# A change to a kernel

A Trainium2 kernel in Tile. Each change is traced through the code before it is run; then its result is given, and at the end why.

## The inputs

From the reference program:

~~~python
D_MODEL = 1024
BATCH = 1
SEQ = 512
DEPTH = 1
CONF_DIM = D_MODEL
CONF_KERNEL = 31
SSM_EXPAND = 2
SSM_INNER = SSM_EXPAND * D_MODEL
SSM_HEAD_DIM = 64
SSM_HEADS = SSM_INNER // SSM_HEAD_DIM
SSM_GROUPS = 4
SSM_STATE = 128
SSM_CONV = 5
SSM_CHUNK = 128
SSM_CONV_CH = SSM_INNER + 2 * SSM_GROUPS * SSM_STATE
IN_SPLITS = (2 * CONF_DIM, SSM_INNER, SSM_INNER, SSM_GROUPS * SSM_STATE,
             SSM_GROUPS * SSM_STATE, SSM_HEADS, SSM_HEADS, D_MODEL, D_MODEL)
IN_COLS = sum(IN_SPLITS)
N_EXPERTS = 32
TOP_K = 4
D_FF = D_MODEL
SWIGLU_ALPHA = 1.702
SWIGLU_LIMIT = 7.0
MOE_BLOCK = 128
EPS = 1e-6
kernel_name = "hybrid_conformer_ssd_moe_encoder"
~~~

The reference program's inputs, by name, type and shape:

~~~text
x: float32 [1, 512, 1024]
c: float32 [1, 1024]
ada_w: float32 [1, 1024, 6144]
ada_b: float32 [1, 6144]
norm_mix_g: float32 [1, 1024]
w_in: float32 [1, 1024, 9280]
conf_dw_w: float32 [1, 31, 1024]
conf_dw_b: float32 [1, 1024]
conf_ln_g: float32 [1, 1024]
conf_ln_b: float32 [1, 1024]
conf_out_w: float32 [1, 1024, 1024]
conf_out_b: float32 [1, 1024]
ssm_conv_w: float32 [1, 5, 3072]
ssm_conv_b: float32 [1, 3072]
dt_bias_f: float32 [1, 32]
dt_bias_b: float32 [1, 32]
a_log_f: float32 [1, 32]
a_log_b: float32 [1, 32]
ssm_d: float32 [1, 32]
ssm_norm_g: float32 [1, 2048]
ssm_out_w: float32 [1, 2048, 1024]
w_o: float32 [1, 1024, 1024]
norm_ffn_g: float32 [1, 1024]
router_w: float32 [1, 1024, 32]
router_b: float32 [1, 32]
w_gu: float32 [1, 32, 1024, 2048]
b_gu: float32 [1, 32, 2048]
w_down: float32 [1, 32, 1024, 1024]
b_down: float32 [1, 32, 1024]
final_ada_w: float32 [1024, 2048]
final_ada_b: float32 [2048]
final_norm_g: float32 [1024]
~~~

## The kernel

This version passes the check below. Parts that the changes do not touch are left out, as marked.

~~~python
import math
from contextlib import ExitStack
import concourse.bass as bass
import concourse.tile as tile
from concourse import mybir
from concourse._compat import with_exitstack
F32 = mybir.dt.float32
F32R = mybir.dt.float32r
BF16 = mybir.dt.bfloat16
I32 = mybir.dt.int32
U32 = mybir.dt.uint32
AF = mybir.ActivationFunctionType
ALU = mybir.AluOpType
PSUM = bass.MemoryType.PSUM
DRAM = bass.MemoryType.DRAM
P = 128
T = 512
NT = T // P
D = 1024
KT = D // P
HEADS = 32
HD = 64
NG = 4
HG = HEADS // NG
CONF_K = 31
SSM_K = 5
NE = 32
TOPK = 4
DFF = 1024
EPS = 1e-6
ALPHA = 1.702
LIMIT = 7.0
C_CONF_A, C_CONF_G, C_Z, C_XS, C_B, C_C, C_DT, C_GC, C_GS = (
    0, 1024, 2048, 4096, 6144, 6656, 7168, 7232, 8256)
@with_exitstack
def encoder_layer_kernel(ctx: ExitStack, tc: tile.TileContext, a, out):
    nc = tc.nc
    V, S, G, PE = nc.vector, nc.scalar, nc.gpsimd, nc.tensor
    const = ctx.enter_context(tc.tile_pool(name="const", bufs=1))
    dram = ctx.enter_context(tc.tile_pool(name="dram", bufs=1, space=DRAM))
    def rows_to_all(ap):
        n = ap.shape[-1]
        return bass.AP(tensor=ap.tensor, offset=ap.offset, ap=[[0, P], [1, n]])
    ones = const.tile([P, P], F32, name="ones")
    V.memset(ones, 1.0)
    ident = const.tile([P, P], F32, name="ident")
    upper = const.tile([P, P], F32, name="upper")
    lower = const.tile([P, P], F32, name="lower")
    G.affine_select(out=upper, in_=ones, pattern=[[1, P]], base=0, channel_multiplier=-1,
                    compare_op=ALU.is_ge, fill=0.0)
    G.affine_select(out=lower, in_=ones, pattern=[[-1, P]], base=0, channel_multiplier=1,
                    compare_op=ALU.is_ge, fill=0.0)
    V.tensor_mul(ident, upper, lower)
    mhalf = const.tile([P, NT], F32, name="mhalf")
    V.memset(mhalf, -0.5)
    sel = const.tile([2 * HEADS, HEADS], F32R, name="sel")
    V.tensor_add(sel, ident[:2 * HEADS, :HEADS], ident[:2 * HEADS, HEADS:2 * HEADS])
    selw = const.tile([P, HEADS], F32, name="selw")
# ... lines 59 to 62 left out
    dconst = dense.enter_context(tc.tile_pool(name="dconst", bufs=1))
    onesd = dconst.tile([P, P], F32, name="onesd")
    V.memset(onesd, 1.0 / D)
    ps = dense.enter_context(tc.tile_pool(name="ps", bufs=1, space=PSUM, reuse_waits="tile"))
    wp = dense.enter_context(tc.tile_pool(name="wp", bufs=1, reuse_waits="tile"))
    sb = dense.enter_context(tc.tile_pool(name="sb", bufs=1, reuse_waits="tile"))
    sb1 = dense.enter_context(tc.tile_pool(name="sb1", bufs=1, reuse_waits="tile"))
    sb0 = start.enter_context(tc.tile_pool(name="sb0", bufs=1, reuse_waits="tile", side="right"))
    def bank(tag, name, shape=(P, T)):
        bufs = {"mm": 3, "arg": 1, "cv": 1, "ss": 3}[tag]
        return ps.tile(list(shape), F32, tag=tag, bufs=bufs, name=name)
    NWRAW, NWS = 2, 3
    nsplit = [0]
    def wload(src, dims, name):
        raw = wp.tile([P] + dims, F32, tag="raw", bufs=NWRAW, name=name + "_raw")
        nc.sync.dma_start(raw, src)
        return raw, dims, name
    def wsplit(loaded):
        raw, dims, name = loaded
        hi = wp.tile([P] + dims, F32R, tag="hi", bufs=NWS, name=name + "_hi")
        lo = wp.tile([P] + dims, F32R, tag="lo", bufs=NWS, name=name + "_lo")
        S.copy(hi, raw)
        nsplit[0] += 1
        (G if nsplit[0] % 2 == 0 else V).tensor_sub(lo, raw, hi.bitcast(F32))
        return hi, lo
# ... lines 88 to 90 left out
    def group_tiles(g):
        return ([("B", g), ("C", g)] + [("X", 4 * g + j) for j in range(4)] + [("Z", 4 * g + j) for j in range(4)])
# ... lines 93 to 95 left out
    def weave(x, y):
        out_, x, y = [], list(x), list(y)
        while x or y:
            if x:
                out_.append(x.pop(0))
            if y:
                out_.append(y.pop(0))
        return out_
# ... lines 104 to 107 left out
        tiles = group_tiles(g)
# ... lines 109 to 113 left out
    def src_of(t):
        kind, i = t
        if kind == "co":
            return w_co[:, :, i * P:(i + 1) * P], [KT, P]
        if kind in ("so", "sp"):
            return w_so[:, 0 if kind == "so" else 1, :, i * P:(i + 1) * P], [KT, P]
        if kind == "dt":
            return w_in[:, :, C_DT:C_DT + 2 * HEADS], [KT, 2 * HEADS]
        c0 = {"a": C_CONF_A, "g": C_CONF_G, "X": C_XS, "Z": C_Z, "B": C_B, "C": C_C, "gc": C_GC, "gs": C_GS}[kind]
        return w_in[:, :, c0 + i * P:c0 + (i + 1) * P], [KT, P]
    loaded, parts, halves, ypart, hpart = {}, {}, {}, {}, {}
    def do_load(n):
        if n < len(seq) and n not in loaded and n not in parts:
            src, dims = src_of(seq[n])
            loaded[n] = wload(src, dims, f"w{seq[n][0]}{seq[n][1]}")
    def do_split(n):
        if n < len(seq) and n not in parts:
            parts[n] = wsplit(loaded.pop(n))
    cin = sb0.tile([KT, P], F32, name="cin")
    nc.sync.dma_start(cin, a["c"][0].rearrange("(k p) -> k p", p=P))
    xt = sb0.tile([P, NT, D], F32, name="xt")
    ada_w, ada_b = a["ada_w"][0], a["ada_b"][0]
    prm0 = sb0.tile([3 * KT, P], F32, name="prm0")
# ... lines 137 to 141 left out
    for q in range(2):
        for h in range(2):
            for k in range(KT):
                raw = sb0.tile([P, T], F32, tag="araw", bufs=8, name=f"ada{q}{h}_{k}")
# ... lines 146 to 150 left out
    cact = sb0.tile([KT, P], F32, name="cact")
    S.activation(cact, cin, AF.Tanh, scale=0.5)
# ... lines 153 to 157 left out
    cT = const.tile([P, KT], F32, name="cT")
    V.tensor_copy(cT, pc[:, :KT])
    pm0 = dconst.tile([P, 3 * KT], F32, name="pm0")
    V.tensor_copy(pm0, pc[:, 32:56])
    V.tensor_scalar(pm0[:, 2 * KT:], pm0[:, 2 * KT:], 1.0, None, ALU.add)
    ssq = sb0.tile([P, NT], F32, name="ssq")
    rstd = sb0.tile([P, NT], F32, name="rstd")
    junk = sb0.tile([P, D], F32, name="junk")
    for tt in range(NT):
        S.activation(junk, xt[:, tt, :], AF.Square, accum_out=ssq[:, tt:tt + 1])
    S.activation(rstd, ssq, AF.Copy, bias=EPS, scale=1.0 / D)
# ... lines 169 to 172 left out
    for k in range(KT):
        pt = bank("mm", f"xT{k}")
        for tt in range(NT):
            PE.transpose(pt[:, tt * P:(tt + 1) * P], xt[:, tt, k * P:(k + 1) * P], ident)
        xT = sb0.tile([P, T], F32, name=f"xTs{k}")
# ... lines 178 to 181 left out
    uh = [sb.tile([P, T], F32R, tag="U", bufs=16, name=f"uh{k}") for k in range(KT)]
    ul = [sb.tile([P, T], F32R, tag="U", bufs=16, name=f"ul{k}") for k in range(KT)]
    KH = KT // 2
    def u_half(q):
        accs = [sb0.tile([P, T], F32, tag="acc", bufs=4, name=f"acc{q}{h}") for h in range(2)]
# ... lines 187 to 194 left out
        sh1 = const.tile([P, KH], F32, name=f"sh1{q}")
        sg1 = const.tile([P, KH], F32, name=f"sg1{q}")
# ... lines 197 to 206 left out
    def product_part(n, ks, pt):
        t = seq[n]
        hi, lo = parts[n]
        if t[0] == "dt":
            pt = pt[:2 * HEADS]
        for k in ks:
            rh, rl = (hpart[k] if t[0] == "co" else ypart[k] if t[0] == "so" else ypart[KT + k] if t[0] == "sp"
                      else (uh[k], ul[k]))
            PE.matmul(pt, hi[:, k, :], rh, start=(k == 0 and t[0] != "sp"), stop=False)
            PE.matmul(pt, hi[:, k, :], rl, start=False, stop=False)
            PE.matmul(pt, lo[:, k, :], rh, start=False, stop=(k == KT - 1 and t[0] != "so"))
        return pt
# ... lines 219 to 226 left out
    prm1 = sb0.tile([NP1, D], F32, name="prm1")
# ... lines 228 to 230 left out
    prm2 = sb0.tile([6, 3072], F32, name="prm2")
    nc.gpsimd.dma_start(prm2[0:5, :], a["ssm_conv_w"][0])
    nc.gpsimd.dma_start(prm2[5:6, :], a["ssm_conv_b"][0][None, :])
    prm3 = sb0.tile([16, P], F32, name="prm3")
    nc.gpsimd.dma_start(prm3, a["ssm_norm_g"][0].rearrange("(k p) -> k p", p=P))
    dtb = dconst.tile([P, 2, HEADS], F32, name="dtb")
    alog = dconst.tile([P, 2, HEADS], F32, name="alog")
    drow = dconst.tile([P, HEADS], F32, name="drow")
# ... lines 239 to 243 left out
    c2 = dconst.tile([P, 24, 6], F32, name="c2")
# ... lines 245 to 248 left out
    ssm_ng = dconst.tile([P, 16], F32, name="ssm_ng")
    S.copy(ssm_ng, pp[:, 160:176])
    pp = bank("ss", "pp1")
    c1 = dconst.tile([P, KT, NP1], F32, name="c1")
# ... lines 253 to 259 left out
    sbs = mixer.enter_context(tc.tile_pool(name="sbs", bufs=1, reuse_waits="tile", side="right"))
    shared = {"th", "HC", "m1", "lnsum", "lnmu", "araw", "adacc"}
    HCB, DMB = 8, 3
    def w512(tag, bufs, name, dt_=F32):
        return (sb1 if tag in shared else sbs).tile([P, T], dt_, tag=tag, bufs=bufs, name=name)
    def small(name, tag=None):
        return sbs.tile([P, NT, 2, HEADS], F32, tag=tag or name, bufs=2 if tag else 1, name=name)
    def bc4(t):
        return t[:, None].to_broadcast([P, NT, 2, HEADS])
    aneg = sbs.tile([P, 2, HEADS], F32, name="aneg")
    dt, dta, cdec, eA, wst, ddt = (small(n) for n in ("dt", "dta", "cdec", "eA", "wst", "ddt"))
    rsrc = [sbs.tile([64, T], F32, name=f"rsrc{d}") for d in range(2)]
    rcol = [sbs.tile([P, T], F32R, name=f"rcol{d}") for d in range(2)]
    rrow = [[sbs.tile([P, 4, P], F32R, name=f"rrow{j}{d}") for d in range(2)] for j in range(2)]
# ... lines 274 to 325 left out
    def conv5(ps_in, ct):
        acc = w512("cv5", 2, f"v{ct}")
        S.activation(acc, ps_in, AF.Identity, scale=c2[:, ct, 2:3], bias=c2[:, ct, 5:6])
        for k in (0, 1, 3, 4):
            s = k - SSM_K // 2
            lo_, hi_ = max(0, -s), T - max(0, s)
            V.scalar_tensor_tensor(acc[:, lo_:hi_], ps_in[:, lo_ + s:hi_ + s], c2[:, ct, k:k + 1],
                                   acc[:, lo_:hi_], ALU.mult, ALU.add)
        return acc
    def silu2(dst, half):
        t = w512("th", 2, "th")
        S.activation(t, half, AF.Tanh)
        V.scalar_tensor_tensor(dst, t, 1.0, half, ALU.add, ALU.mult)
    def transposes(src, name):
        pt = bank("mm", name)
        for c in range(NT):
            PE.transpose(pt[:, c * P:(c + 1) * P], src[:, c * P:(c + 1) * P], ident)
        return pt, pt.rearrange("p (c n) -> p c n", c=NT)
    grp, gates, merged, tl = {}, {}, [], {}
    hcs, m1s = {}, {}
    m1_d = dram.tile([KT, P, T], F32, name="m1_d")
    gs_d = dram.tile([KT, P, T], F32, name="gs_d")
    ysT_d = dram.tile([16, P, T], F32, name="ysT_d")
    def group(g):
        if g not in grp:
            grp[g] = dict(
                bT=w512("bT", 2, f"bT{g}"), cT=w512("cT", 2, f"cT{g}"),
                btm=sbs.tile([P, NT, P], F32, tag="btm", bufs=2, name=f"btm{g}"),
                x=sbs.tile([P, NT, T], F32, tag="XZ", bufs=3, name=f"xtm{g}"))
        return grp[g]
    def post(t, pt):
        kind, i = t
# ... lines 358 to 365 left out
        elif kind in ("B", "C"):
# ... lines 367 to 382 left out
        elif kind == "Z":
# ... lines 384 to 387 left out
            if j == 0:
                g["z"] = sbs.tile([P, NT, T], F32, tag="XZ", bufs=3, name=f"z{i // 4}")
# ... lines 390 to 415 left out
        elif kind == "co":
# ... lines 417 to 421 left out
            h_, l_ = (tl["mg"].tile([P, T], F32R, tag="Y", bufs=16, name=f"m{j}{i}") for j in "hl")
# ... lines 423 to 426 left out
    def head8(t, c, d, h0):
        return t[:, c, d, h0:h0 + HG, None].to_broadcast([P, HG, HD])
    def v8(t):
        return t.rearrange("p (h e) -> p h e", h=HG)
    def ssd(g):
# ... lines 432 to 434 left out
        H = {}
        todo = [(0, 0), (1, 3), (0, 1), (1, 2), (0, 2), (1, 1)]
        prev = {0: None, 1: None}
        def weighted(d, c):
            xw = w512("xw", 2, f"xw{g}{d}{c}")
            G.tensor_mul(v8(xw), v8(xtm[:, c, :]), head8(wst, c, d, h0))
            return xw
# ... lines 442 to 462 left out
        def args(c, half):
# ... lines 464 to 477 left out
            dm = sbs.tile([P, 4, P], F32, tag="dm", bufs=DMB, name=f"dm{g}{c}{half}")
# ... lines 479 to 485 left out
        def begin(c):
            cs = slice(c * P, (c + 1) * P)
            pcb = bank("ss", f"cb{g}{c}")
            PE.matmul(pcb[:, :P], bT[:, cs], cTt[:, cs], start=True, stop=True)
            cb = sbs.tile([P, P], F32, tag="cb", bufs=2, name=f"cb{g}{c}")
            S.copy(cb, pcb[:, :P])
            cbd = sbs.tile([P, 1], F32, tag="cbd", bufs=2, name=f"cbd{g}{c}")
            cbj = sbs.tile([P, P], F32, tag="cbj", bufs=1, name=f"cbj{g}{c}")
            V.scalar_tensor_tensor(cbj, cb, 1.0, ident, ALU.mult, ALU.mult, accum_out=cbd)
            deff = sbs.tile([P, HG], F32, tag="deff", bufs=2, name=f"deff{g}{c}")
            V.scalar_tensor_tensor(deff, dt[:, c, 1, h0:h0 + HG], cbd, drow[:, h0:h0 + HG], ALU.mult, ALU.add)
            return cb, deff
        def carried(c, deff):
            acc = w512("yacc", 2, f"yacc{g}{c}")
            G.tensor_mul(v8(acc), v8(xtm[:, c, :]), deff[:, :, None].to_broadcast([P, HG, HD]))
            cs = slice(c * P, (c + 1) * P)
            for d in (0, 1):
                if (d, c) in H:
                    po = bank("ss", f"po{g}{c}{d}")
                    PE.matmul(po, cTt[:, cs], H[d, c], start=True, stop=True)
                    t1 = w512("t1", 2, f"t1{g}{c}{d}")
                    V.tensor_mul(v8(t1), v8(po), head8(eA, c, d, h0))
                    G.tensor_add(acc, acc, t1)
            return acc
        def masked(dm, cb):
            G.tensor_mul(dm, dm, cb[:, None, :].to_broadcast([P, 4, P]))
        def product(c, half, dm, py):
            for i in range(4):
                h = 4 * half + i
                PE.matmul(py[:, h * HD:(h + 1) * HD], dm[:, i, :], xtm[:, c, h * HD:(h + 1) * HD],
                          start=True, stop=True)
        def gated(c, acc, py):
            z = q["z"]
            V.tensor_add(acc, acc, py)
            V.tensor_mul(acc, acc, z[:, c, :])
            sq = sbs.tile([P, 1], F32, tag="sq", bufs=2, name=f"sq{g}{c}")
            yj = w512("t1", 2, f"yj{g}{c}")
            S.activation(yj, acc, AF.Square, accum_out=sq)
            S.activation(sq, sq, AF.Copy, bias=4 * EPS, scale=1.0 / T)
            G.tensor_tensor(sq, sq, mhalf[:, 0:1], ALU.pow)
            S.activation(acc, acc, AF.Copy, scale=sq)
        def out_(c, acc):
            cs = slice(c * P, (c + 1) * P)
            pt = bank("ss", f"yT{g}{c}")
            for j in range(4):
                PE.transpose(pt[:, j * P:(j + 1) * P], acc[:, j * P:(j + 1) * P], ident)
            yT = w512("yT", 1, f"yT{g}{c}")
            S.copy(yT, pt)
            nc.sync.dma_start(ysT_d[4 * g:4 * g + 4, :, cs].rearrange("k p t -> p k t"),
                              yT.rearrange("p (k t) -> p k t", k=4))
# ... lines 536 to 574 left out
    def conf_norm():
# ... lines 576 to 582 left out
        PE.matmul(pm, onesd, sm, start=True, stop=True)
# ... lines 584 to 604 left out
        rs4 = sb1.tile([P, NT], F32, name="lnrs4")
# ... lines 606 to 617 left out
        for i in range(KT):
# ... lines 619 to 622 left out
            x1_, x2_ = (tl["hp"].tile([P, T], F32R, name=f"ht{j}{i}") for j in "hl")
# ... lines 624 to 627 left out
    ada_d = dram.tile([48, P], F32, name="ada_d")
    adac = sb1.tile([P, 48], F32, name="adac")
# ... lines 630 to 632 left out
        def columns(i, h, acc):
            pt = bank("ss", f"ada{i}{h}")
            for j in range(4):
                PE.matmul(pt[:, j:j + 1], acc[:, j * P:(j + 1) * P], ones[:, 0:1], start=True, stop=True)
            V.tensor_copy(adac[:, 8 * i + 4 * h:8 * i + 4 * h + 4], pt[:, 0:4])
# ... lines 638 to 669 left out
        pt = bank("ss", "adaT")
# ... lines 671 to 674 left out
    def y_parts(k):
        yr = w512("araw", 3, f"yr{k}")
        nc.sync.dma_start(yr, ysT_d[k])
        if k < KT:
            h_, l_ = (tl["mg"].tile([P, T], F32R, tag="Y", bufs=16, name=f"y{j}{k}") for j in "hl")
        else:
            h_, l_ = (sb.tile([P, T], F32R, tag="U", bufs=16, name=f"y{j}{k}") for j in "hl")
        S.activation(h_, yr, AF.Copy, scale=ssm_ng[:, k:k + 1])
        V.scalar_tensor_tensor(l_, yr, ssm_ng[:, k:k + 1], h_.bitcast(F32), ALU.mult, ALU.subtract)
        ypart[k] = (h_, l_)
    def product_of(n):
        t = seq[n]
        if n in early:
            return product_part(n, range(KH, KT), early.pop(n))
        if t[0] == "sp":
            pt = halves.pop(t[1])
        else:
            pt = bank("mm", f"p{t[0]}{t[1]}")
        if t[0] == "so":
            halves[t[1]] = pt
        return product_part(n, range(KT), pt)
    def open_tail():
        tl["g2"] = tl["keep"].tile([P, D], F32, name="row_g2")
        tl["sc"] = sc = tl_stack.enter_context(tc.tile_pool(name="tlc", bufs=1, reuse_waits="tile", side="right"))
        for nm in ("g1", "gv", "sh2"):
            tl[nm] = sc.tile([P, D], F32, name="row_" + nm)
        for nm, i in (("g1", 0), ("sh2", 1), ("gv", 2), ("g2", 3)):
            nc.sync.dma_start(tl[nm], rows_to_all(ada_d[8 * i:8 * i + 8, :].rearrange("a b -> (a b)")))
        g_ = sc.tile([P, D], F32, tag="vtm", bufs=2, name="g_")
        nc.sync.dma_start(g_, rows_to_all(a["norm_ffn_g"][0]))
        V.scalar_tensor_tensor(tl["gv"], tl["gv"], 1.0, g_, ALU.add, ALU.mult)
        V.tensor_scalar(tl["g1"], tl["g1"], 0.5, None, ALU.mult)
    def open_router():
        sc = tl["sc"]
        rw = sc.tile([P, KT, NE], F32, name="rw")
        nc.sync.dma_start(rw, a["router_w"][0].rearrange("(k p) e -> p k e", p=P))
        rb = sc.tile([P, NE], F32, name="rb")
        nc.sync.dma_start(rb, rows_to_all(a["router_b"][0]))
        rr_ = sc.tile([3 * KT, P], F32, tag="rr", bufs=1, name="rrows")
        nc.sync.dma_start(rr_[0:2 * KT], ada_d[8:24, :])
        nc.sync.dma_start(rr_[2 * KT:], a["norm_ffn_g"][0].rearrange("(k p) -> k p", p=P))
        pt = ob("rcols")
        PE.transpose(pt[:, 0:3 * KT], rr_, ident[:3 * KT, :3 * KT])
        rc = sc.tile([P, 3, KT], F32, name="rc")
        V.tensor_copy(rc.rearrange("p j k -> p (j k)"), pt[:, 0:3 * KT])
        V.scalar_tensor_tensor(rc[:, 1], rc[:, 1], 1.0, rc[:, 2], ALU.add, ALU.mult)
        pt = ob("rshift")
# ... lines 722 to 728 left out
    WOE = 2
    def load_wo():
        k = len(wo_load)
        raw = wr.tile([P, D], F32, tag="wraw", bufs=3, name=f"wraw{k}")
        wo_load.append((nc.sync.dma_start(raw, a["w_o"][0, k * P:(k + 1) * P, :]), raw))
    def split_wo():
        k = len(wo)
        raw = wo_load[k][1]
        hi = (wr if k < WOE else wl).tile([P, D], F32R, name=f"woh{k}")
        lo = (wr if k < WOE else wl).tile([P, D], F32R, name=f"wol{k}")
        S.copy(hi, raw)
        V.tensor_sub(lo, raw, hi.bitcast(F32))
        wo.append((hi, lo))
# ... lines 742 to 746 left out
    slot = 0
# ... lines 748 to 773 left out
    def ada_rate(n):
        if "keep" in tl:
            return NADA[2] if "taps" in tl else 0
        return NADA[0] if ADA0 < n < ADA1 else NADA[1] if n > ADA2 else 0
    while n < len(seq):
        t = seq[n]
        if t == ("gs", SSD_END):
# ... lines 781 to 785 left out
            tl["keep"] = ctx.enter_context(tc.tile_pool(name="keep", bufs=1, reuse_waits="tile", side="right"))
            tl["mg"] = tl_mg.enter_context(tc.tile_pool(name="mg", bufs=1, reuse_waits="tile", side="right"))
            wr = tl_mg.enter_context(tc.tile_pool(name="wr", bufs=1, reuse_waits="tile", side="right"))
            tl["hp"] = tl_hp.enter_context(tc.tile_pool(name="hp", bufs=1, reuse_waits="tile", side="right"))
# ... lines 790 to 812 left out
        pt = product_of(n)
# ... lines 814 to 828 left out
    NRAW, NEARLY, NHL, HK = 7, 6, 4, 2
    NS, ND, NSMALL, NOVR = 2, 2, 16, 24
    NB, HB, FIXED = NE + ND, P // 2, 100
    NLARGE = NE - NS - NSMALL
# ... lines 833 to 835 left out
    ovr = keep.tile([1, 2 * NOVR + 2], I32, name="ovr")
    osel = keep.tile([2 * NE, NOVR], F32R, name="osel")
    selb = keep.tile([2 * NE, NB], F32R, name="selb")
    expb = keep.tile([1, NB], I32, name="expb")
    w_0 = keep.tile([P, NS], F32, name="w_0")
    toks_0 = keep.tile([P, NS], I32, name="toks_0")
    w_b = keep.tile([P, NB], F32, name="w_b")
    toks_b = keep.tile([P, NB], I32, name="toks_b")
    iota_e = keep.tile([P, NE], F32, name="iota_e")
    moe = ExitStack()
    mw = moe.enter_context(tc.tile_pool(name="mw", bufs=1, reuse_waits="tile"))
    scp = moe.enter_context(tc.tile_pool(name="scp", bufs=1, reuse_waits="tile"))
    tlps, tlw = ExitStack(), ExitStack()
    ps = tlps.enter_context(tc.tile_pool(name="tlps", bufs=1, space=PSUM, reuse_waits="tile"))
    wl = tlw.enter_context(tc.tile_pool(name="wl", bufs=1, reuse_waits="tile"))
    def ob(name):
        return ps.tile([P, T], F32, tag="o", bufs=3, name=name)
    def wa_(name):
        return ps.tile([P, T], F32, tag="wa", bufs=4, name=name)
    def wo_product(tt, n, ks, pt):
        ts_, cs = slice(tt * P, (tt + 1) * P), slice(n * T, (n + 1) * T)
        for k in ks:
            l, r = [m[:, ts_] for m in merged[k]], wo[k]
            PE.matmul(pt, l[0], r[0][:, cs], start=(k == 0), stop=False)
            PE.matmul(pt, l[1], r[0][:, cs], start=False, stop=False)
            PE.matmul(pt, l[0], r[1][:, cs], start=False, stop=(k == KT - 1))
    def load_x(tt):
        x1.append(x1p.tile([P, D], F32, tag="x1", bufs=X1B, name=f"x1_{tt}"))
        nc.sync.dma_start(x1[tt], a["x"][0, tt * P:(tt + 1) * P, :])
# ... lines 865 to 873 left out
    x1p = tl_stack.enter_context(tc.tile_pool(name="x1p", bufs=1, reuse_waits="tile", side="right"))
    su = scp.tile([P, P], BF16, name="su")
    sub_ = scp.tile([P, P], F32, name="sub_")
    V.tensor_sub(sub_, upper, ident)
    V.tensor_copy(su, sub_)
    ones_b = scp.tile([P, P], BF16, name="ones_b")
    V.memset(ones_b, 1.0)
    G.iota(iota_e, pattern=[[1, NE]], base=0, channel_multiplier=0, allow_small_or_imprecise_dtypes=True)
    zero_c = scp.tile([P, 1], F32, name="zero_c")
    V.memset(zero_c, 0.0)
    iota_r = scp.tile([P, P], F32, name="iota_r")
    G.iota(iota_r, pattern=[[1, P]], base=0, channel_multiplier=0, allow_small_or_imprecise_dtypes=True)
    rpos = scp.tile([P, NB], F32, name="rpos")
    def put(places_, first):
        places_ = list(places_)
        step = places_[1] - places_[0] if len(places_) > 1 else 1
        G.iota(rpos[:, places_[0]:places_[-1] + 1:step], pattern=[[1, len(places_)]], base=first, channel_multiplier=0,
               allow_small_or_imprecise_dtypes=True)
# ... lines 892 to 900 left out
    NONE = 2 * T
    tok = scp.tile([P, NT], I32, name="tok")
    G.iota(tok, pattern=[[P, NT]], base=0, channel_multiplier=1)
    tokm = scp.tile([P, NT], F32, name="tokm")
    V.tensor_copy(tokm, tok)
    V.tensor_scalar(tokm, tokm, float(-NONE), None, ALU.add)
    tab_d = dram.tile([(T + HB) * NE, 2], I32, name="tab_d")
    v_d = dram.tile([T, D], F32, name="v_d")
    y_d = dram.tile([T, D], F32, name="y_d")
# ... lines 910 to 921 left out
    pslot = ps.tile([P, T], F32, tag="slot", bufs=1, name="pslot")
    zero_b = scp.tile([P, P], BF16, name="zero_b")
# ... lines 924 to 926 left out
    def chain(tt):
        ts_ = slice(tt * P, (tt + 1) * P)
        def st(name, n, dt_=F32, bufs=2):
            return (scp if bufs == NT else sc).tile([P] + (n if isinstance(n, list) else [n]), dt_, tag=name, bufs=bufs,
                                                    name=f"{name}{tt}")
        vT = st("vT", [KT, P], bufs=1)
        v = sc.tile([P, D], F32, tag="vtm", bufs=2, name=f"v{tt}")
        sq, sq2 = st("vsq", 1), st("vsq2", 2)
        def half(n, pt):
            cs = slice(n * T, (n + 1) * T)
            V.tensor_mul(pt, pt, tl["g1"][:, cs])
            V.tensor_add(x1[tt][:, cs], x1[tt][:, cs], pt)
            pt = ob(f"vT{tt}{n}")
            for k in range(4):
                PE.transpose(pt[:, k * P:(k + 1) * P], x1[tt][:, (4 * n + k) * P:(4 * n + k + 1) * P], ident)
            cp = S.copy(vT[:, 4 * n:4 * n + 4, :], pt.rearrange("p (k t) -> p k t", k=4))
            with tc.issue_after(cp.ins):
                S.activation(v[:, cs], x1[tt][:, cs], AF.Square, accum_out=sq2[:, n:n + 1])
# ... lines 945 to 960 left out
        S.activation(sq, sq, AF.Copy, bias=EPS, scale=1.0 / D)
# ... lines 962 to 975 left out
        V.max(out=mx, in_=lg)
        V.max_index(out=ix, in_max=mx, in_values=lg)
# ... lines 978 to 1003 left out
        V.tensor_reduce(out=rk, in_=oh, axis=mybir.AxisListType.X, op=ALU.add)
# ... lines 1005 to 1028 left out
    def go_on(tt, n):
        for _ in range(n):
            next(chains[tt])
# ... lines 1032 to 1044 left out
    def places():
        H = 2 * NE
        pplace = ps.tile([P, 2, T], F32, tag="dn", bufs=1, name="pplace")
        def pbk(name):
            return pplace[:, 1, :]
        work = ms.tile([P, D], F32, tag="hh", bufs=2, name="pwork")
        used = [360]
        def t1(name, n=1, rows_=H):
            used[0] += n
            return work[:rows_, used[0] - n:used[0]]
# ... lines 1055 to 1075 left out
        V.tensor_reduce(out=rank, in_=gt[:, NS:], axis=mybir.AxisListType.X, op=ALU.add)
# ... lines 1077 to 1086 left out
        for s_ in slots:
            pst = pbk("pst")
            PE.transpose(pst[:H, 0:P], s_, ident)
            t_ = ms.tile([H, P], F32, tag="hl", bufs=2, name=f"slotsT{len(sT)}")
# ... lines 1091 to 1101 left out
        su64 = ms.tile([H, 2, NE], F32, tag="hh", bufs=2, name="su64")
# ... lines 1103 to 1112 left out
        V.tensor_reduce(out=nb, in_=fl, axis=mybir.AxisListType.X, op=ALU.add)
# ... lines 1114 to 1141 left out
    def scatter_table():
        fill = ms.tile([P, (T + HB) * NE // P, 2], I32, tag="hy", bufs=3, name="fill")
        V.memset(fill[:, :, 0], NONE)
        V.memset(fill[:, :, 1], 0)
        nc.sync.dma_start(tab_d.rearrange("(p n) c -> p n c", p=P), fill)
        scats = []
        for tt in range(NT):
            for k in range(TOPK):
                scats.append(nc.gpsimd.indirect_dma_start(
                    out=tab_d, out_offset=bass.IndirectOffsetOnAxis(ap=dests[tt][:, k:k + 1], axis=0),
                    in_=ents[tt][:, k, :], in_offset=None))
        for n, s1 in enumerate(scats):
            for s2 in scats[:n]:
                tc.declare_no_dep(s1.ins, s2.ins, reason="rows of other assignments")
    ovr_d = dram.tile([2, NOVR], I32, name="ovr_d")
    regs = {}
    steps = [[p] + [NE + d for d in range(ND) if double_at[d] == p] for p in range(NE)]
    small = set(small_at) | set(range(NE, NB))
    def rows(b):
        return slice(0, HB if b in small else P)
    def expert(s):
        if s not in regs:
            regs[s] = nc.sync.value_load(expb[0:1, s:s + 1], min_val=0, max_val=NE - 1)
        return regs[s]
    def weights_of(s):
        if s < NS:
            return a["w_gu"][0, s], a["w_down"][0, s]
        e_ = expert(s)
        return (a["w_gu"][0][bass.ds(e_, 1)].rearrange("o p n -> (o p) n"),
                a["w_down"][0][bass.ds(e_, 1)].rearrange("o p n -> (o p) n"))
    chunks = []
    def mixed(s):
        return 0 < s < NE - 1 and len(steps[s]) == len(steps[s - 1]) == 1
    for s in range(NE + 1):
        gu_ = [("gu", s, k) for k in range(KT)] if s < NE else []
        dn_ = [("dn", s - 1, k) for k in range(4)] if s > 0 else []
        if mixed(s):
            chunks += gu_[0:4] + dn_[0:1] + gu_[4:6] + dn_[1:2] + gu_[6:] + dn_[2:]
        else:
# ... lines 1181 to 1184 left out
    def m_load(n, dma=nc.sync):
        if n >= len(chunks):
            return
        kind, s, k = chunks[n]
        wg, wd = weights_of(s)
        j = n % NRAW
        raw = (mw if j < NEARLY else mw2).tile([P, 2 * DFF], F32, tag=f"raw{j}", bufs=1, name=f"mr{n}")
        double = len(steps[s]) == 2
        if kind == "gu" and not double:
            last_load[0] = dma.dma_start(raw, wg[k * P:(k + 1) * P, :])
        elif kind == "gu":
            n_, kp = divmod(k, 4)
            for kk in range(2):
                r = (2 * kp + kk) * P
                nc.sync.dma_start(raw[:, kk * D:(kk + 1) * D].rearrange("p (h c) -> p h c", h=2),
                                  wg[r:r + P, :].rearrange("p (h m) -> p h m", h=2)[:, :, n_ * T:(n_ + 1) * T])
        elif not double:
            last_load[0] = nc.sync.dma_start(raw.rearrange("p (k n) -> p k n", k=2),
                              wd[2 * k * P:2 * (k + 1) * P, :].rearrange("(k p) n -> p k n", p=P))
        else:
            n_, kq = divmod(k, 2)
            nc.sync.dma_start(raw.rearrange("p (k n) -> p k n", k=4),
                              wd[4 * kq * P:4 * (kq + 1) * P, n_ * T:(n_ + 1) * T].rearrange("(k p) n -> p k n", p=P))
        raws[n] = raw
    with tc.issue_after(wo_load[-1][0].ins):
        for n in range(NEARLY):
            m_load(n)
    ms = mw2 = None
    slot = {}
    def m_split(n):
        if n >= len(chunks):
            return
        raw = raws.pop(n)
        hi = mh.tile([P, 2 * DFF], F32R, tag="hi", bufs=NHL, name=f"mh{n}")
        lo = mh.tile([P, 2 * DFF], F32R, tag="lo", bufs=NHL, name=f"ml{n}")
        S.copy(hi, raw)
        V.tensor_sub(lo, raw, hi.bitcast(F32))
        hls[n] = (hi, lo)
    order = [b for st_ in steps for b in st_]
    def gather_block(b, w_, tok_, sel_):
        if b in order:
            x_ = xg[order.index(b) % 2]
        else:
            x_ = ms.tile([P, D], F32, tag="sg", bufs=1, name="xo")
            V.memset(x_, 0.0)
        r = rows(b)
        x_ = x_[r]
        gathered.append(nc.gpsimd.indirect_dma_start(
            out=x_, out_offset=None, in_=v_d, in_offset=bass.IndirectOffsetOnAxis(ap=tok_[r], axis=0),
            bounds_check=T - 1, oob_is_err=False))
        slot[b] = dict(w=w_[r], tok=tok_[r], sel=sel_, x=x_)
    def gather(s):
        if s >= NE:
            return
        for b in steps[s]:
            if b < NS:
                gather_block(b, w_0[:, b:b + 1], toks_0[:, b:b + 1], sel[:, b:b + 1])
            else:
                gather_block(b, w_b[:, b:b + 1], toks_b[:, b:b + 1], selb[:, b:b + 1])
    def two_parts(src, name, b, scale=None):
        n = HB if b in small else P
        pt = ps.tile([P, KT, P], F32, tag="tr", bufs=1, name="tr" + name)[:, :, :n]
        for k in range(KT):
            PE.transpose(pt[:, k, :], src[:, k * P:(k + 1) * P], ident[:n, :n])
        both = ms.tile([P, KT, P], F32R, tag=name + "h", bufs=2, name=name + "h")
        if b in small:
            hi, lo = both[:, :, :n], both[:, :, n:]
        else:
            hi, lo = both, ms.tile([P, KT, P], F32R, tag=name + "l", bufs=2, name=name + "l")
        if scale is None:
            S.copy(hi, pt)
            V.tensor_sub(lo, pt, hi.bitcast(F32))
        else:
            S.activation(hi, pt, AF.Copy, scale=scale)
            V.scalar_tensor_tensor(lo, pt, scale, hi.bitcast(F32), ALU.mult, ALU.subtract)
        return both if b in small else hi, lo
    def x_parts(s):
        if s < NE:
            for b in steps[s]:
                if b in small:
                    slot[b]["fold"] = f_ = folds[small_at.index(b) % 2 if b < NE else 2]
                    G.tensor_copy(f_[:HB, :HB], selb[:, b:b + 1].bitcast(F32).to_broadcast([H2, HB]))
                slot[b]["xT"] = two_parts(slot[b]["x"], "x", b)
    SILU_LIMIT = ALPHA * LIMIT / (1.0 + math.exp(-ALPHA * LIMIT))
    def act(b, gate, up, c0, n):
        q, r = slot[b], rows(b)
        if "h" not in q:
            q["h"] = ms.tile([P, DFF], F32, tag="hy", bufs=3, name=f"h{b}")[r]
        sg = ms.tile([P, DFF], F32, tag="sg", bufs=1, name=f"sg{b}")[r, c0:c0 + n]
        h = q["h"][:, c0:c0 + n]
        S.activation(sg, gate[r], AF.Silu, scale=ALPHA)
        V.tensor_scalar(h, up[r], LIMIT + 1.0, 1.0 - LIMIT, ALU.min, ALU.max)
        V.scalar_tensor_tensor(h, sg, SILU_LIMIT, h, ALU.min, ALU.mult)
    def h_parts(blocks):
        for b in blocks:
            slot[b]["hT"] = two_parts(slot[b].pop("h"), "h", b, 1.0 / ALPHA)
    def leave(b, cols, pd):
        q, r = slot[b], rows(b)
        if "y" not in q:
            q["y"] = ms.tile([P, D], F32, tag="hy", bufs=3, name=f"y{b}")[r]
        V.scalar_tensor_tensor(q["y"][:, cols], pd[r], q["w"], tl["g2"][r, cols], ALU.mult, ALU.mult)
    def scatter(b):
        q = slot.pop(b)
        nc.gpsimd.indirect_dma_start(out=y_d, out_offset=bass.IndirectOffsetOnAxis(ap=q["tok"], axis=0),
                                     in_=q["y"], in_offset=None, bounds_check=T - 1, oob_is_err=False,
                                     compute_op=ALU.add)
    def bias(pt, b, tab, cols):
        PE.matmul(pt, slot[b]["sel"].to_broadcast([2 * NE, P]), tab[:2 * NE, cols], start=False, stop=True)
    def three3(pt, l, r, k, w, cols, first):
        PE.matmul(pt, l[:, k, :], w[0][:, cols], start=first, stop=False)
        PE.matmul(pt, r[:, k, :], w[0][:, cols], start=False, stop=False)
        PE.matmul(pt, l[:, k, :], w[1][:, cols], start=False, stop=False)
    def two2(pt, l, k, w, cols, first):
        PE.matmul(pt, l[:, k, :], w[0][:, cols], start=first, stop=False)
        PE.matmul(pt, l[:, k, :], w[1][:, cols], start=False, stop=(k == KT - 1))
    def lower(pt, tab):
        S.copy(tab[HB:], pt[HB:])
    def folded(pt, b, tab):
        PE.matmul(pt, slot[b]["fold"], tab, start=False, stop=True, skip_group_check=True)
    def banks(tag, b):
        return ps.tile([P, 2, T], F32, tag=tag, bufs=1, name=f"{tag}_{b}")
    def flat(pt):
        return pt.rearrange("p j n -> p (j n)")
    def parts(b, src, k, pt, w, cols, first):
        if b in small:
            two2(pt, slot[b][src][0], k, w, cols, first)
        else:
            three3(pt, *slot[b][src], k, w, cols, first)
    pend, late = {}, []
    def act_small(b, gate, up, cols):
        for (pt, c0, n), at in zip(((gate, 0, D), (up, D, D)) if cols is None else
                                   ((gate, cols.start, T), (up, D + cols.start, T)), range(2)):
            for j in range(n // T):
                folded(pt[:, j * T:(j + 1) * T], b, bgu[:, c0 + j * T:c0 + (j + 1) * T])
        act(b, gate, up, 0 if cols is None else cols.start, D if cols is None else T)
    def out_small(b, pt, cols, last):
        for c0 in range(cols.start, cols.stop, T):
            folded(pt[:, c0 - cols.start:c0 - cols.start + T], b, bdn[:, c0:c0 + T])
            leave(b, slice(c0, c0 + T), pt[:, c0 - cols.start:c0 - cols.start + T])
        if last:
            scatter(b)
    def m_product(n, kind, blocks, k):
        w = hls.pop(n)
        b = blocks[0]
        if kind == "gu" and len(blocks) == 1:
            if k == 0:
                pend["gu"] = [banks(f"gu{i}", b) for i in range(2)]
            gate, up = (flat(x) for x in pend["gu"])
            for j in range(4):
                cs, pt = slice(j * T, (j + 1) * T), pend["gu"][j // 2][:, j % 2, :]
                parts(b, "xT", k, pt, w, cs, k == 0)
                if k == KT - 1 and b not in small:
                    bias(pt, b, bgu, cs)
            if k == KT - 1:
                if b in small:
                    lower(gate, bgu[:, 0:D])
                    lower(up, bgu[:, D:])
                    late.append(lambda: act_small(b, gate, up, None))
                else:
                    act(b, gate, up, 0, D)
        elif kind == "gu":
            n_, kp = divmod(k, 4)
            if kp == 0:
                pend["gu"] = [banks(tag, b_) for tag, b_ in zip(("dn", "gu0") if n_ else ("gu0", "gu1"), blocks)]
            for kk in range(2):
                for i, b_ in enumerate(blocks):
                    for h in range(2):
                        cs = slice(kk * D + h * T, kk * D + (h + 1) * T)
                        parts(b_, "xT", 2 * kp + kk, pend["gu"][i][:, h, :], w, cs, kp == 0 and kk == 0)
            if kp == 3:
                cols = slice(n_ * T, (n_ + 1) * T)
                (g1_, u1_), (g2_, u2_) = ([x[:, h, :] for h in range(2)] for x in pend["gu"])
                for h, pt in enumerate((g1_, u1_)):
                    bias(pt, b, bgu, slice(h * D + n_ * T, h * D + (n_ + 1) * T))
                act(b, g1_, u1_, n_ * T, T)
                for h, pt in enumerate((g2_, u2_)):
                    lower(pt, bgu[:, h * D + n_ * T:h * D + (n_ + 1) * T])
                late.append(lambda: act_small(blocks[1], g2_, u2_, cols))
        elif len(blocks) == 1:
            if k == 0:
                pend["dn"] = banks("gu0" if b == NE - 1 else "dn", b)
            for kk in range(2):
                for j in range(2):
                    cs = slice(kk * D + j * T, kk * D + (j + 1) * T)
                    parts(b, "hT", 2 * k + kk, pend["dn"][:, j, :], w, cs, k == 0 and kk == 0)
            if k == 3:
                pt = flat(pend["dn"])
                if b in small:
                    lower(pt, bdn)
                    out_small(b, pt, slice(0, D), True)
                else:
                    for j in range(2):
                        cs = slice(j * T, (j + 1) * T)
                        bias(pt[:, cs], b, bdn, cs)
                        leave(b, cs, pt[:, cs])
                    scatter(b)
        else:
            n_, kq = divmod(k, 2)
            if kq == 0:
                pend["dn"] = banks("gu1" if n_ else "dn", b)
            for kk in range(4):
                for i, b_ in enumerate(blocks):
                    parts(b_, "hT", 4 * kq + kk, pend["dn"][:, i, :], w, slice(kk * T, (kk + 1) * T), kq == 0 and kk == 0)
            if kq == 1:
                cs, (p1_, p2_) = slice(n_ * T, (n_ + 1) * T), [pend["dn"][:, i, :] for i in range(2)]
                bias(p1_, b, bdn, cs)
                leave(b, cs, p1_)
                if n_:
                    scatter(b)
                lower(p2_, bdn[:, cs])
                late.append(lambda: out_small(blocks[1], p2_, cs, n_ == 1))
    tlw.close()
    mw2 = moe.enter_context(tc.tile_pool(name="mw2", bufs=1, reuse_waits="tile"))
    xgp = moe.enter_context(tc.tile_pool(name="xgp", bufs=1, reuse_waits="tile"))
    xg = [xgp.tile([P, D], F32, name=f"xg{j}") for j in range(2)]
    for x_ in xg:
        G.memset(x_, 0.0)
    for n in range(NEARLY, NRAW):
        m_load(n)
    with tc.issue_after(last_load[0].ins):
        nc.sync.dma_start(v_d[(NT - 1) * P:, :], vs[-1])
    gather(0)
    gather(1)
    tl_stack.close()
    tl_mg.close()
    mh = moe.enter_context(tc.tile_pool(name="mh", bufs=1, reuse_waits="tile"))
    ms = moe.enter_context(tc.tile_pool(name="ms", bufs=1, reuse_waits="tile"))
    slots12 = ms.tile([P, 4 * NE], F32, name="slots12")
    S.copy(slots12, pslot[:, 0:4 * NE])
    slots = [slots12[:, 0:2 * NE], slots12[:, 2 * NE:]]
    tlps.close()
    ps = moe.enter_context(tc.tile_pool(name="mps", bufs=1, space=PSUM, reuse_waits="tile"))
    with tc.issue_after(routed.ins):
        m_split(0)
        x_parts(0)
        for n in range(1, NHL - 1):
            m_split(n)
# ... lines 1422 to 1424 left out
    bgu = ms.tile([P, 2 * DFF], F32R, name="bgu")
    bdn = ms.tile([P, D], F32R, name="bdn")
    folds = [ms.tile([P, P], F32R, name=f"fold{j}") for j in range(3)]
    for f_ in folds:
        G.memset(f_[:, HB:].bitcast(F32), 0.0)
        S.copy(f_[HB:, :HB], ident[HB:, HB:])
    biases = []
    for b_, src, more in ((bgu[:H2, 0:D], a["b_gu"][0][:, 0:D], 0.0), (bgu[:H2, D:], a["b_gu"][0][:, D:], 1.0),
                          (bdn[:H2], a["b_down"][0], 0.0)):
        raw = ms.tile([H2, D], F32, tag="hy", bufs=3, name="braw")
        for j in range(2):
            nc.gpsimd.dma_start(raw[j * NE:(j + 1) * NE, :], src)
        biases.append((b_, raw, more))
    def bias_table(b_, raw, more):
        if more:
            V.tensor_scalar(raw, raw, more, None, ALU.add)
        S.copy(b_, raw)
        V.tensor_sub(b_[NE:], raw[NE:], b_[NE:].bitcast(F32))
    def final_rows():
        for x_, nm, i in zip(xg, ("shf", "gf"), (4, 5)):
            tl[nm] = x_
            nc.sync.dma_start(x_, rows_to_all(ada_d[8 * i:8 * i + 8, :].rearrange("a b -> (a b)")))
        tl["g_"] = ms.tile([P, D], F32, tag="hy", bufs=3, name="gfin")
        nc.sync.dma_start(tl["g_"], rows_to_all(a["final_norm_g"]))
    for n, (kind, s, k) in enumerate(chunks):
# ... lines 1450 to 1454 left out
        if n == len(chunks) - 4:
            with tc.issue_after(last_load[0].ins):
                final_rows()
        m_split(n + NHL - 1)
        now, late[:] = list(late), []
        m_product(n, kind, steps[s], k)
        for f_ in now:
            f_()
        if s == 0 and kind == "gu" and k < KT - 1:
            next(placing, None)
            if k >= KT - 1 - len(biases):
                bias_table(*biases[k - KT + 1 + len(biases)])
        if kind == "gu" and k == (4 if s == 0 else 6 if mixed(s) else KT - 1):
            x_parts(s + 1)
        if kind == "gu" and k == KT - 1:
            gather(s + 2)
        if kind == "gu" and s > 0 and k == 1:
            h_parts(steps[s - 1])
        if kind == "dn" and s == NE - 2 and k == 3:
            h_parts(steps[s + 1])
    V.scalar_tensor_tensor(tl["gf"], tl["gf"], 1.0, tl["g_"], ALU.add, ALU.mult)
    with tc.For_i(0, n_any, 1):
        scatter_table()
    with tc.For_i(0, n_rest, 1) as b:
        er = ms.tile([1, 2], I32, tag="er", bufs=1, name="er")
# ... lines 1480 to 1482 left out
        os_ = ms.tile([2 * NE, 1], F32R, tag="os", bufs=1, name="os_")
        V.tensor_copy(os_, osel[:, bass.ds(b, 1)])
        t_ = ms.tile([P, 2], I32, tag="otab", bufs=1, name="otab")
        nc.sync.dma_start(t_, tab_d.rearrange("(r e) c -> r e c", e=NE)[bass.ds(r_, P), bass.ds(e_, 1), :]
                          .rearrange("r e c -> r (e c)"))
        regs[NE] = e_
        steps.append([NB])
        base = len(chunks)
        chunks.extend([("gu", NE, k) for k in range(KT)] + [("dn", NE, k) for k in range(4)])
        gather_block(NB, t_[:, 1:2].bitcast(F32), t_[:, 0:1], os_)
        for n in range(base, min(base + NRAW, len(chunks))):
# ... lines 1494 to 1497 left out
        for n in range(base, len(chunks)):
# ... lines 1499 to 1502 left out
            if n == base + KT - 1:
                h_parts([NB])
    fin = []
    for tt in range(NT):
        f12 = mw.tile([P, 2, D], F32, tag=f"raw{tt}", bufs=1, name=f"fin{tt}")
        f1, f2 = f12[:, 0, :], f12[:, 1, :]
        nc.sync.dma_start(f1, y_d[tt * P:(tt + 1) * P, :])
        sq = ms.tile([P, 1], F32, name=f"fsq{tt}")
        S.activation(f2, f1, AF.Square, accum_out=sq)
        S.activation(sq, sq, AF.Copy, bias=EPS, scale=1.0 / D)
        G.tensor_tensor(sq, sq, mhalf[:, 0:1], ALU.pow)
        V.scalar_tensor_tensor(f2, f1, sq, tl["gf"], ALU.mult, ALU.mult)
        fin.append(f2)
    for tt in range(NT):
        for n in range(2):
            cs = slice(n * T, (n + 1) * T)
            (G if tt == 0 else V).tensor_add(fin[tt][:, cs], fin[tt][:, cs], tl["shf"][:, cs])
        nc.sync.dma_start(out[0, tt * P:(tt + 1) * P, :], fin[tt])
    moe.close()
_INS = ['x', 'c', 'ada_w', 'ada_b', 'norm_mix_g', 'w_in', 'conf_dw_w', 'conf_dw_b', 'conf_ln_g', 'conf_ln_b', 'conf_out_w', 'conf_out_b', 'ssm_conv_w', 'ssm_conv_b', 'dt_bias_f', 'dt_bias_b', 'a_log_f', 'a_log_b', 'ssm_d', 'ssm_norm_g', 'ssm_out_w', 'w_o', 'norm_ffn_g', 'router_w', 'router_b', 'w_gu', 'b_gu', 'w_down', 'b_down', 'final_ada_w', 'final_ada_b', 'final_norm_g']
_OUTS = [((1, 512, 1024), 'float32')]
def kernel(**inputs):
    import numpy as _np
    import concourse.bacc as _bacc
    import concourse.tile as _tile
    from concourse import mybir as _mybir
# ... lines 1529 to 1531 left out
    for name in _INS:
        a = _np.ascontiguousarray(inputs[name])
        if a.dtype.kind in "iu":
            a = a.astype(_np.int64)
        arrays[f"in_{name}_dram"] = a
        args.append(nc.dram_tensor(f"in_{name}_dram", a.shape, _mybir.dt.from_np(a.dtype), kind="ExternalInput").ap())
    for i, (shape, dtype) in enumerate(_OUTS):
        dt = _mybir.dt.from_np(_np.dtype(dtype))
        args.append(nc.dram_tensor(f"out_{i}_dram", shape, dt, kind="ExternalOutput").ap())
# ... lines 1541 to 1546 left out
~~~

## The check

Each version is built for the chip and then run in the instruction-level simulator with its race detector on. The run must end, and the outputs must be finite and agree with the reference within bounds. A version can fail by a data race, a semaphore race, a deadlock, NaN or inf, wrong values, a read of memory that it has not written, or a refusal by the build. The simulator fills memory that was never written with NaN and refuses most reads of bytes that still belong to an earlier tile. Tile gives a tile its slot at its first write; tiles of one tag take their slots in the order in which the code first writes them, while other ready work may be reordered; a deadlock over slots is found when the kernel is built.

## Change 1, to the kernel above

~~~diff
--- before.py
+++ after.py
@@ -1,5 +1,5 @@
 import math
-from contextlib import ExitStack
+from contextlib import ExitStack, contextmanager
 import concourse.bass as bass
 import concourse.tile as tile
 from concourse import mybir
@@ -1211,14 +1211,21 @@
             m_load(n)
     ms = mw2 = None
     slot = {}
+    last_of = {}
+    @contextmanager
+    def queued():
+        with ExitStack() as st_:
+            for i in last_of.values():
+                st_.enter_context(tc.issue_after(i.ins))
+            yield
     def m_split(n):
         if n >= len(chunks):
             return
         raw = raws.pop(n)
         hi = mh.tile([P, 2 * DFF], F32R, tag="hi", bufs=NHL, name=f"mh{n}")
         lo = mh.tile([P, 2 * DFF], F32R, tag="lo", bufs=NHL, name=f"ml{n}")
-        S.copy(hi, raw)
-        V.tensor_sub(lo, raw, hi.bitcast(F32))
+        last_of["ACT"] = S.copy(hi, raw)
+        last_of["DVE"] = V.tensor_sub(lo, raw, hi.bitcast(F32))
         hls[n] = (hi, lo)
     order = [b for st_ in steps for b in st_]
     def gather_block(b, w_, tok_, sel_):
@@ -1293,10 +1300,10 @@
     def three3(pt, l, r, k, w, cols, first):
         PE.matmul(pt, l[:, k, :], w[0][:, cols], start=first, stop=False)
         PE.matmul(pt, r[:, k, :], w[0][:, cols], start=False, stop=False)
-        PE.matmul(pt, l[:, k, :], w[1][:, cols], start=False, stop=False)
+        last_of["PE"] = PE.matmul(pt, l[:, k, :], w[1][:, cols], start=False, stop=False)
     def two2(pt, l, k, w, cols, first):
         PE.matmul(pt, l[:, k, :], w[0][:, cols], start=first, stop=False)
-        PE.matmul(pt, l[:, k, :], w[1][:, cols], start=False, stop=(k == KT - 1))
+        last_of["PE"] = PE.matmul(pt, l[:, k, :], w[1][:, cols], start=False, stop=(k == KT - 1))
     def lower(pt, tab):
         S.copy(tab[HB:], pt[HB:])
     def folded(pt, b, tab):
@@ -1337,11 +1344,13 @@
                     bias(pt, b, bgu, cs)
             if k == KT - 1:
                 if b in small:
-                    lower(gate, bgu[:, 0:D])
-                    lower(up, bgu[:, D:])
+                    with queued():
+                        lower(gate, bgu[:, 0:D])
+                        lower(up, bgu[:, D:])
                     late.append(lambda: act_small(b, gate, up, None))
                 else:
-                    act(b, gate, up, 0, D)
+                    with queued():
+                        act(b, gate, up, 0, D)
         elif kind == "gu":
             n_, kp = divmod(k, 4)
             if kp == 0:
@@ -1370,13 +1379,15 @@
             if k == 3:
                 pt = flat(pend["dn"])
                 if b in small:
-                    lower(pt, bdn)
-                    out_small(b, pt, slice(0, D), True)
+                    with queued():
+                        lower(pt, bdn)
+                    late.append(lambda: out_small(b, pt, slice(0, D), True))
                 else:
                     for j in range(2):
                         cs = slice(j * T, (j + 1) * T)
                         bias(pt[:, cs], b, bdn, cs)
-                        leave(b, cs, pt[:, cs])
+                        with queued():
+                            leave(b, cs, pt[:, cs])
                     scatter(b)
         else:
             n_, kq = divmod(k, 2)
@@ -1392,7 +1403,10 @@
                 if n_:
                     scatter(b)
                 lower(p2_, bdn[:, cs])
-                late.append(lambda: out_small(blocks[1], p2_, cs, n_ == 1))
+                if n_:
+                    out_small(blocks[1], p2_, cs, True)
+                else:
+                    late.append(lambda: out_small(blocks[1], p2_, cs, False))
     tlw.close()
     mw2 = moe.enter_context(tc.tile_pool(name="mw2", bufs=1, reuse_waits="tile"))
     xgp = moe.enter_context(tc.tile_pool(name="xgp", bufs=1, reuse_waits="tile"))
@@ -1458,20 +1472,25 @@
         m_split(n + NHL - 1)
         now, late[:] = list(late), []
         m_product(n, kind, steps[s], k)
-        for f_ in now:
-            f_()
+        with queued():
+            for f_ in now:
+                f_()
         if s == 0 and kind == "gu" and k < KT - 1:
             next(placing, None)
             if k >= KT - 1 - len(biases):
                 bias_table(*biases[k - KT + 1 + len(biases)])
-        if kind == "gu" and k == (4 if s == 0 else 6 if mixed(s) else KT - 1):
-            x_parts(s + 1)
-        if kind == "gu" and k == KT - 1:
-            gather(s + 2)
-        if kind == "gu" and s > 0 and k == 1:
-            h_parts(steps[s - 1])
-        if kind == "dn" and s == NE - 2 and k == 3:
-            h_parts(steps[s + 1])
+        with queued():
+            if kind == "gu" and k == (4 if s == 0 else 6 if mixed(s) else KT - 1):
+                x_parts(s + 1)
+            if kind == "gu" and k == KT - 1:
+                gather(s + 2)
+            if kind == "gu" and s > 0 and k == 1:
+                h_parts(steps[s - 1])
+            if kind == "dn" and s == NE - 2 and k == 3:
+                h_parts(steps[s + 1])
+    for f_ in late:
+        f_()
+    late.clear()
     V.scalar_tensor_tensor(tl["gf"], tl["gf"], 1.0, tl["g_"], ALU.add, ALU.mult)
     with tc.For_i(0, n_any, 1):
         scatter_table()
~~~

### Trace

1. The hunks in order.
   - The import gains `contextmanager`.
   - `last_of` and `queued()` are added. `m_split` records its ACT copy and DVE subtract.
   - `three3` and `two2` record their last matmul.
   - In the single gu branch, `lower` or `act` goes inside `queued()`.
   - In the single dn branch, `lower` and `leave` are queued, and the small block's `out_small` moves to `late` (PSUM tag "dn" or "gu0", tables `bdn` and `fold`, tag "hy").
   - In the double dn branch, `out_small` for n_=1 runs at once (tag "gu1"), while n_=0 stays late.
   - In the main loop, late functions, `x_parts`, `gather` and `h_parts` are queued, and `late` is drained after the loop.

2. Names. `queued()` enters one `tc.issue_after(i.ins)` per entry of `last_of`. The first m_splits fill ACT and DVE before the main loop, and the first gu chunk fills PE. Each edge binds only instructions of its own engine, so the Pool copies into `fold` and the gathers get none. The edges only add order and remove no wait. The possible new harm is therefore a cycle, or a late reader overtaken by a rewrite.

3. Could an ACT or DVE edge close a cycle through the splits? At chunk n the newest split is n+3. Tag "hi" has 4 slots, so split n+3 reuses the slot of n-1 and needs the matmuls of n-1 and the load of n+3. Take n=7, s=0, k=7: `act(0)` goes behind the copy and subtract of chunk 10, which need chunk 6's matmuls. Those come before everything queued at 7. In a middle trip the lateness of functions from n-1 is bounded the same way: they are traced after chunk n's matmuls, whose split was traced three chunks before. The raw slot of n+3 was freed by split n-4. At the end `m_split` returns early and the recorded instructions are merely old. No backward edge appears.

4. Could a PE edge close a cycle over PSUM slots? A late function's `folded` matmuls now follow the last product matmul of the next chunk. If that chunk first writes a bufs=1 tag still held by the late function's tile, its first matmul waits for the release, and the release waits for `folded` behind it. Each late holder needs a check of what comes next.
   - Single small gu, k=7, in a mixed step: it holds gu0 and gu1. The next chunk is dn k=2, which continues the tile taken at dn k=0. Clear.
   - Single small dn, k=3, in a mixed step: it holds "dn". The next chunk is gu k=0 of step s+1, which takes gu0 and gu1. Their earlier readers, `act` or `act_small`, ran by dn k=2. The next "dn" tile in a mixed step comes after gu k=3. Clear.
   - Step 30 small: late on "dn". The next chunk is dn k=0 of step 31, and `banks("gu0" if b == NE - 1 else "dn", b)` gives gu0. Clear.
   - Double gu, k=3: the late block is in gu1. The k=4 chunk takes "dn" and "gu0", and gu0's tile was read by the immediate `act`. Clear on these tags.
   - Double dn, k=1: late on "dn". The k=2 chunk takes "gu1". Clear.
   - Double dn, k=3: it holds "gu1", which the next gu k=0 would want. This is the one that would cycle if still late, and the change runs it at once: `out_small(blocks[1], p2_, cs, True)`.

5. The non-mixed order is in left-out lines, as are `small_at` and `double_at`. Double gu k=7 leaves its second block in gu0, so a gu k=0 directly behind it would cycle; likewise a dn k=3 directly before a double's gu k=4. Whether either adjacency exists cannot be read here. `h_parts(steps[s - 1])` at gu k=1 requires dn after it, and dn behind all of gu would avoid both. For step 0, `b < NS` uses `w_0` and `toks_0`, and its early gather fits a large, single block whose `act` is not late. This stays a residual risk, not a finding.

6. Is `bdn` overwritten before the delayed reader? `lower(pt, bdn)` writes rows 64 to 127 at dn k=3, and the delayed `folded` reads them one chunk later. The next `lower` into `bdn` is at a later dn k=3, or k=1 of a double, so the read is traced first and Tile adds the dependency. In the double, k=1 uses columns 0:512 and k=3 columns 512:1024. The late half runs at k=2, before the immediate k=3 half, so `q["y"]` exists and is complete when `scatter` pops the slot.

7. Is `fold` rewritten in the widened window? The delay spans only the next chunk, gu k=0 of s+1, or dn k=0 of 31. `x_parts` runs at gu k=4, 6 or 7. No fold write enters the window. The selection of two folds by `small_at.index(b) % 2` was already under the same pressure, as x_parts(s+1) precedes dn k=3 of s-1.

8. Tag "hy" has 3 slots. For a middle trip: h of s, then y of s-1, now written after gu k=0 of s+1. `h_parts` at k=1 comes after the late call in trace order. With a double at s, the two h tiles plus y of s-1 make three. At the end, `final_rows` puts `gfin` in first, at the fourth chunk from the end, then a late y30 and then y31. h31 was consumed by `h_parts` at dn k=3 of step 30. gfin, y30 and y31 are three. It fits.

9. PSUM bits: `folded` has start=False on a bank whose group was opened with start=True at k=0. Matmuls in between go to other banks. As the Trainium skill's PSUM page states, the clearing matmul touches only its own 2 KiB bank in the written quadrants, so the partial sums keep their bits. `lower` on ACT writes only SBUF and reads `pt`; with `folded` on the same bank, Tile's bank tracking orders ACT against PE.

10. Closures: `b`, `pt`, `blocks`, `p2_`, `cs` are locals of one `m_product` call and not rebound afterwards. The last chunk's late entry is emptied by `for f_ in late` before the scatter table and the overflow loop. Block NB=34 is outside `small`, so the overflow loop appends nothing late. Its products and splits pass through the same functions; their surrounding lines are left out.

11. Accumulating scatters: the delayed `scatter(b)` still follows both `leave` calls. It accumulates into `y_d`, which Tile orders against the other scatters and the final reads. Its operands `w`, `tok` and `y` are still live.

12. Weighing. The riskiest new access is the delayed `folded` into the "dn" bank behind the next chunk's matmuls. It closes because that next chunk takes gu0 and gu1, or gu0 for block 31, and because the one conflicting case, double k=3, no longer waits. What remains is a slot deadlock if the unseen non-mixed order puts a rival tag next. The forecast is a pass.

Verdict before the run: it passes the check (chance of passing: 82 in 100).

### Result

The version passed the check. It also gave the right result on a Trainium2 chip.

## Why change 1 passed

A near version deadlocked:

~~~text
DeadlockException: Deadlock detected!
Tile gu1_13_11043 (needed by I-11050, InstMatmult from kernel.py::1301) is waiting for a slot of tag 'gu1' of pool 'mps' (bufs=1); all of that tag's slots are held by gu1_11_10980.
Tile mh156_11063 (needed by I-11065, InstTensorCopy from kernel.py::1227) is waiting for a slot of tag 'hi' of pool 'mh' (bufs=4); all of that tag's slots are held by mh152_10946, mh153_10976, mh154_11006, mh155_11038.
Tile mr163_11142 (needed by I-11143, InstDMACopy from kernel.py::1202) is waiting for a slot of tag 'raw2' of pool 'mw' (bufs=1); all of that tag's slots are held by mr156_10974.
[cut]
~~~

From that version to this one:

~~~diff
--- before.py
+++ after.py
@@ -1404,5 +1404,8 @@
                     scatter(b)
                 lower(p2_, bdn[:, cs])
-                late.append(lambda: out_small(blocks[1], p2_, cs, n_ == 1))
+                if n_:
+                    out_small(blocks[1], p2_, cs, True)
+                else:
+                    late.append(lambda: out_small(blocks[1], p2_, cs, False))
     tlw.close()
     mw2 = moe.enter_context(tc.tile_pool(name="mw2", bufs=1, reuse_waits="tile"))
~~~

The risky place is the late work now traced inside `with queued():`. `last_of["PE"]` is the last product matmul of the current chunk, so late `folded` matmuls must issue behind it. If that chunk first needs a one-slot PSUM tag that the late work still reads, neither can proceed.

In the near version, `late.append(lambda: out_small(blocks[1], p2_, cs, n_ == 1))` postponed the second half of a double step too. Its tile is `gu1_11`, from `banks("gu1" if n_ else "dn", b)`. With 8 chunks for s=0 and 12 for each s from 1 to 31, gu 13 starts at chunk 152. The message fits: mh152 to mh155 are held, and `gu1_13` is wanted by a matmul in `three3`. That matmul waits for `gu1_11`, which the late `folded` still has to add to and `leave` to read, while `folded` is queued behind chunk 152's last matmul. The mh156 and mr163 waits likely follow from this stall. The cycle rule is Tile's one-slot release plus the added edge.

Here `if n_:` calls `out_small(blocks[1], p2_, cs, True)` at once, before gu 13 is traced. The half with n_=0 stays late: it holds "dn", and the next chunk takes "gu1". The kernel before the change also kept both halves late, but `for f_ in now:` added no edge, so those matmuls could issue earlier.

The trace in hindsight. Step 4 decided it, naming the double's dn k=3 on gu1 as the case that would cycle if late; the near version's message confirms it. Step 5 rested on left-out lines for the non-mixed order. The message supports dn k=3 of step 11 sitting at chunk 151, directly before gu 13 at 152, and the pass settles that neither feared adjacency deadlocks in this build. Step 7 leaned partly on the fold choice already being under the same pressure, with `small_at` unprinted; the pass shows right values for this run only. Step 8 took block 30 as small, which is also unprinted.

To carry over. When postponed matmuls gain an issue-after edge to the current chunk's last matmul, check for each postponed reader that this chunk does not first need the one-slot PSUM tag the reader still holds.
